# A change to a kernel

A Trainium2 kernel in raw Bass. Each change is traced through the code before it is run; then its result is given, and at the end why.

## The inputs

From the reference program:

~~~python
D_MODEL = 1024
BATCH = 1
SEQ = 1024
DEPTH = 1
N_MEM = 256
MLA_HEADS = 8
MLA_NOPE = 64
MLA_ROPE = 32
MLA_V = 64
MLA_Q_RANK = 256
MLA_KV_RANK = 128
MLA_WIDTH = MLA_HEADS * MLA_V
RET_HEADS = 4
RET_DK = 128
RET_DV = 128
RET_CHUNK = 128
RET_WIDTH = RET_HEADS * RET_DV
X_HEADS = 4
X_HEAD_DIM = D_MODEL // X_HEADS
D_FF = 2816
CONV_W = 3
Q_BLOCK = 128
ROPE_THETA = 10000.0
EPS = 1e-6
IN_WIDTH = MLA_Q_RANK + MLA_KV_RANK + MLA_ROPE + 2 * RET_HEADS * RET_DK + 2 * RET_WIDTH + 2 * D_MODEL
kernel_name = "hybrid_mla_retention_gated_block"
_drawn_inputs = setup_inputs
def setup_inputs(seed: int = 0) -> dict:
    key = jax.random.key(seed)
    ks = jax.random.split(key, 32)
    f32 = jnp.float32
    L = DEPTH
    def w(k, shape, fan_in):
        return jax.random.normal(k, shape, f32) * (fan_in ** -0.5)
    def gain(k, shape):
        return 1.0 + 0.05 * jax.random.normal(k, shape, f32)
    x = jax.random.normal(ks[0], (BATCH, SEQ, D_MODEL), f32)
    mem = jax.random.normal(ks[1], (BATCH, N_MEM, D_MODEL), f32)
    positions = jnp.broadcast_to(jnp.arange(SEQ, dtype=jnp.int32)[None, :], (BATCH, SEQ))
    return {
        "x": x,
        "mem": mem,
        "positions": positions,
        "g_mix": gain(ks[2], (L, D_MODEL)),
        "w_in": w(ks[3], (L, D_MODEL, IN_WIDTH), D_MODEL),
        "b_gate": 0.01 * jax.random.normal(ks[4], (L, 2 * D_MODEL), f32),
        "g_q_lat": gain(ks[5], (L, MLA_Q_RANK)),
        "w_uq": w(ks[6], (L, MLA_Q_RANK, MLA_HEADS * (MLA_NOPE + MLA_ROPE)), MLA_Q_RANK),
        "g_kv_lat": gain(ks[7], (L, MLA_KV_RANK)),
        "w_ukv": w(ks[8], (L, MLA_KV_RANK, MLA_HEADS * (MLA_NOPE + MLA_V)), MLA_KV_RANK),
        "w_proj_mla": w(ks[9], (L, MLA_WIDTH, D_MODEL), MLA_WIDTH),
        "g_ret": gain(ks[10], (L, RET_WIDTH)),
        "w_proj_ret": w(ks[11], (L, RET_WIDTH, D_MODEL), RET_WIDTH),
        "w_out": w(ks[12], (L, D_MODEL, D_MODEL), D_MODEL),
        "g_cross": gain(ks[13], (L, D_MODEL)),
        "g_mem": gain(ks[14], (L, D_MODEL)),
        "w_xq": w(ks[15], (L, D_MODEL, D_MODEL), D_MODEL),
        "w_xkv": w(ks[16], (L, D_MODEL, 2 * D_MODEL), D_MODEL),
        "w_xo": w(ks[17], (L, D_MODEL, D_MODEL), D_MODEL),
        "g_ffn": gain(ks[18], (L, D_MODEL)),
        "w_up": w(ks[19], (L, D_MODEL, 2 * D_FF), D_MODEL),
        "w_conv": w(ks[20], (L, CONV_W, 2 * D_FF), CONV_W),
        "b_conv": 0.01 * jax.random.normal(ks[21], (L, 2 * D_FF), f32),
        "w_down": w(ks[22], (L, D_FF, D_MODEL), D_FF),
        "g_final": gain(ks[23], (D_MODEL,)),
    }
def setup_inputs(seed=0):
    import zlib
    import numpy as np
    out = dict(_drawn_inputs(seed))
    spreads = {}
    factors = {'b_gate': 8.0,
     'g_q_lat': 8.0,
     'g_kv_lat': 8.0,
     'g_ret': 3.153,
     'g_cross': 8.0,
     'g_mem': 6.977,
     'b_conv': 51.949,
     'g_ffn': 8.0}
    for name, (base, spread) in spreads.items():
        noise = np.random.default_rng([zlib.crc32(name.encode()), seed]).standard_normal(out[name].shape)
        drawn = base * np.exp(spread * noise) if base else spread * noise
        out[name] = __import__('jax').numpy.asarray(drawn.astype(out[name].dtype))
    for name, factor in factors.items():
        out[name] = (out[name] * factor).astype(out[name].dtype)
    return out
~~~

## The kernel

This version passes the check below. Parts that the changes do not touch are left out, as marked.

~~~python
import numpy as np
import concourse.bass as bass
from concourse import mybir
from contextlib import ExitStack
D = 1024
T = 1024
P = 128
H2 = 512
KB = D // P
NT = T // P
CH = H2 // P
NMEM = 256
MB = NMEM // P
RH = 4
RDK = 128
MH = 8
NOPE, ROPE, DV = 64, 32, 64
# ... lines 18 to 22 left out
FB = FF // P
FGROUPS = (6, 6, 6, 4)
EPS = 1e-6
QORDER = (3, 2, 1, 0, 7, 6, 5, 4)
# ... lines 27 to 32 stand in the diff
PI = 3.1415925
TWO_PI_PARTS = (6.25, 0.033203125, -1.7821788787841797e-05, -5.2954e-10)
C_KV, C_KR = QR, QR + KVR
C_RQ = C_KR + ROPE
C_RK, C_RV, C_RG = C_RQ + RH * RDK, C_RQ + 2 * RH * RDK, C_RQ + 3 * RH * RDK
C_GA = C_RQ + 4 * RH * RDK
# ... lines 39 to 45 left out
SLAB0, FF_SLAB0 = starts((("ret", 4 * RH), ("ga", KB), ("gr", 2 * KB), ("lat", 4), ("mla", 4), ("mix", KB // 2),
                          ("out", KB), ("xq", KB), ("xkv", 2 * KB), ("xo", KB)))
NSLAB = FF_SLAB0 + sum(2 * g + KB for g in FGROUPS)
assert NSLAB % SLOTS == 0 and all(v % SLOTS == 0 for v in SLAB0.values())
USE0, FF_USE0 = starts((("ret", 4 * RH), ("ga", KB), ("gr", 2 * KB), ("lat", 4), ("qrow", NT), ("vrow", NT // 2),
                        ("xt", NT), ("mix", KB), ("out", KB), ("xq", KB), ("xkv", KB), ("xa", 2 * XH), ("xo", KB)))
FIN_USE0 = FF_USE0 + sum(2 * g + KB for g in FGROUPS)
# ... lines 53 to 57 left out
CN0, NCONST = starts((("ident", 128), ("tri", 128), ("mask", 128), ("ones", 128), ("inv", NF), ("xi", RH),
                      ("zeta", RH), ("ginv", RH), ("gC", RH), ("eps", 1)))
def build(nc, x, mem, pos, slabs, small, const, out):
# ... lines 61 to 75 left out
    with ctx:
# ... lines 77 to 93 left out
        amax, aneg, asum, ainv = (sb(n, [P, 2, CH]) for n in ("amax", "aneg", "asum", "ainv"))
        ps = ctx.enter_context(nc.psum_tensor("ps", [P, 8, H2], f32))
# ... lines 96 to 98 left out
        yth, ytl = place(64, [("yth", [P, RH, T], 1), ("ytl", [P, RH, T], 1)])
# ... lines 100 to 114 left out
        vrh, vrl, qrow, qr1, qr2 = place(0, [("vrh", [P, NT, MH * DV], 1), ("vrl", [P, NT, MH * DV], 1),
                                             ("qrow", [P, NT, MH * QK], 0), ("qr1", [P, MH, ROPE], 0),
                                             ("qr2", [P, MH, ROPE], 0)])
        mqh, mql, p0h = place(64, [("mqh", [P, 2, H2], 1), ("mql", [P, 2, H2], 1), ("p0h", [P, CH, H2], 1)])
        (p0l,) = place(56, [("p0l", [P, CH, H2], 1)])
        oT, prow, p1h, p1l = place(104, [("oT", [P, RH, T], 0), ("prow", [P, 2, T], 0),
                                         ("p1h", [P, NT, H2], 1), ("p1l", [P, NT, H2], 1)])
        oth, otl = place(32, [("oth", [P, RH, T], 1), ("otl", [P, RH, T], 1)])
# ... lines 123 to 150 left out
        ident = cn[:, CN0["ident"]:CN0["ident"] + P]
# ... lines 152 to 158 left out
        def blk(t, i, lo=0, hi=T):
            return t[:, i, lo:hi] if isinstance(i, int) else t[:, ds(i, 1), lo:hi].rearrange("p a n -> p (a n)")
        def half(b):
            return slice(b * H2, (b + 1) * H2)
# ... lines 163 to 167 left out
        S = {}
        for name in ("ld0 ld1 w_hi w_ready w_used par done0 done1 free0 free1 "
                     "x_ld0 x_ld1 x_ld2 x_ld3 x_ld4 x_ld5 x_ld6 x_ld7 x_sq x_std x_rs x_row xT_t xT_hi xT_lo "
                     "cst angs sinr sins "
                     "rows_qk rot_t rot t_qk qk_hi qk_lo kr_hi kr_lo rows_v v_hi v_lo s_t s_m s_hi s_lo kv_t r_st gn_rc "
# ... lines 173 to 180 stand in the diff
                     "c_y0 c_y c_s c_g c_hi c_lo c_zp o_y out_st0 out_st1").split():
            S[name] = sem(name)
        d_done, d_free = (S["done0"], S["done1"]), (S["free0"], S["free1"])
        block = ctx.enter_context(nc.Block())
# ... lines 185 to 202 left out
        def _(pool):
            def split(i, j):
# ... lines 205 to 209 left out
                pool.tensor_scalar(wh[:, j, :], raw[:, j % RAWS, :], 1.0, None, ALU.mult).then_inc(S["w_hi"], 1)
# ... lines 211 to 219 left out
        def _(pe):
# ... lines 221 to 313 left out
            def back_y(h, u):
# ... lines 315 to 317 left out
                for j in range(CH):
                    l = pe.transpose(ps[:, 7, j * P:(j + 1) * P], yn[:, j * P:(j + 1) * P], ident)
# ... lines 320 to 330 left out
            for j, pair in enumerate(between(0)):
                dense(j, j, j, KB, of(uh, ul), between=pair, freed=int(j > 0))
            with pe.Fori(1, RH) as h:
                for j, pair in enumerate(between(h)):
                    dense(j, 4 * h + j, 4 * h + j, KB, of(uh, ul), between=pair)
            for j, pair in enumerate(between(RH, last=True)):
# ... lines 337 to 340 left out
            pe.wait_ge(S["y_lo"], 2 * RH)
            with pe.Fori(0, KB // 2) as i:
                for j in range(4):
# ... lines 344 to 346 left out
                    else:
                        dense(j, s, u, RH, of(yth, ytl))
# ... lines 349 to 352 left out
            for t in range(NT):
                l = pe.transpose(ps[:, 7, t * ROPE:(t + 1) * ROPE], zkr[:, t * P:(t + 1) * P], ident[0:ROPE, 0:ROPE])
            l.then_inc(S["k_row"], 1)
            for n, (bank, f, l_) in enumerate(((2, True, False), (2, False, True), (4, True, True),
# ... lines 357 to 361 left out
            for b in range(2):
                for j in range(CH):
                    l = pe.transpose(ps[0:QK, 6 + b, j * P:(j + 1) * P], krow[:, CH * b + j, :], ident)
# ... lines 365 to 368 left out
            HW = MH // 2 * QK
# ... lines 370 to 379 left out
            for t in range(NT):
                b = t % 2
                pe.wait_ge(d_free[b], USE0["vrow"] + t // 2)
                l = mm3(ps[:, b, :], ckh[:, t * P:(t + 1) * P], ckl[:, t * P:(t + 1) * P], wh[:, 3, 0:MH * DV],
# ... lines 384 to 390 stand in the diff
                    pe.wait_ge(S["aux_lo"], x_)
                b = n % 2
                if n < 2:
                    l = mm3(ps[0:NOPE, 0, :], wh[:, 2, h * NOPE:(h + 1) * NOPE], wl[:, 2, h * NOPE:(h + 1) * NOPE],
                            ckh[:, half(b)], ckl[:, half(b)], True, True)
                else:
                    if h == 0 and n == 2:
                        pe.wait_ge(S["q_rope"], NT)
                    for j in range(CH):
                        l = pe.transpose(ps[0:QK, 0, j * P:(j + 1) * P], qrow[:, CH * b + j, h * QK:(h + 1) * QK],
                                         ident)
                        if (h, n, j) == (MH - 1, 2, 0):
                            l.then_inc(S["w_used"], 2)
                l.then_inc(S["aux_t"], 1)
            def m_scores(w):
# ... lines 406 to 412 stand in the diff
                q = slice(i % CH * P, (i % CH + 1) * P)
                for c in range(i // CH + 1):
                    n = min(CH, i + 1 - c * CH) * P
                    bank = 2 + 2 * (w % 2) + c
                    diag = c == i // CH
                    keys = slice(c * H2, c * H2 + n)
                    def mask(o=ps[:, bank, n - P:n]):
                        pe.matmul(o, ident_r[:, :], mask_r[:, :], start=False, stop=False, skip_group_check=True)
                    l = mm3(ps[:, bank, 0:n], mqh[0:QK, i // CH, q], mql[0:QK, i // CH, q], kbh[0:QK, p, keys],
                            kbl[0:QK, p, keys], True, True, extra=mask if diag else None)
# ... lines 423 to 429 stand in the diff
                    for c in range(CH * n, min(CH * (n + 1), i + 1)):
                        l = pe.transpose(ps[:, 6 + q % 2, (c % CH) * P:(c % CH + 1) * P],
                                         prow[:, w % 2, c * P:(c + 1) * P], ident)
                    l.then_inc(S["m_ptt"], 1)
            def m_pv(g):
                h, b = divmod(g, 2)
                pe.wait_ge(S["m_ptl"], PIECE0[CH * (g + 1)])
                if g == 0:
# ... lines 438 to 444 stand in the diff
                    qs = slice(max(0, c - CH * b) * P, H2)
                    vv, pp = ((vrh, ph), (vrh, pl), (vrl, ph))[n]
                    return pe.matmul(ps[:, 1, qs], vv[:, c, v], pp[:, c, qs], start=start, stop=stop,
                                     skip_group_check=True)
                one(0, 0, start=True)
                one(0, 1)
                for c in range(1, CH * (b + 1)):
# ... lines 452 to 457 stand in the diff
            m_scores(0)
            m_scores(1)
            for w in range(NW):
                h, r = divmod(w, NT)
                m_turn(w)
                if r in AUX_AT and h + 1 < MH:
                    aux(h + 1, AUX_AT[r])
                if w + 2 < NW:
                    m_scores(w + 2)
                if w and w % CH == 0:
                    m_pv(w // CH - 1)
            m_pv(2 * MH - 1)
# ... lines 470 to 486 stand in the diff
                          first=(m == 0), freed=int(j > 0))
            dense_late(0, SLAB0["out"], USE0["out"], KB, of(mih, mil),
                       lambda k, b: pe.wait_ge(S["mix_lo"], 2 * k + b + 1))
            for j in range(1, 4):
# ... lines 491 to 511 left out
            for n in range(KB // 2):
                for k in range(2):
                    for r in range(MB):
                        l = pe.transpose(ps[:, 4 + n, (2 * k + r) * P:(2 * k + r + 1) * P],
                                         mrow[:, r, (2 * n + k) * P:(2 * n + k + 1) * P], ident)
# ... lines 517 to 530 left out
            def value_rows(m, b):
                pe.wait_ge(d_free[b], USE0["xkv"] + (KB + m) // 2 + 1)
                at_least(pe, S["mv_l"], m)
                for r in range(MB):
                    l = pe.transpose(ps[:, 4, r * P:(r + 1) * P], vT[:, b, r * P:(r + 1) * P], ident)
# ... lines 536 to 542 left out
            def xa_s(v):
                j, b = divmod(v, 2)
                at_least(pe, S["xa_e"], v - 1)
                for t in range(CH):
                    bank = 2 + t // 2 if v % 2 == 0 else 4 + t // 2
                    c = (t % 2) * NMEM
                    q = slice(b * H2 + t * P, b * H2 + (t + 1) * P)
# ... lines 550 to 553 left out
            def xa_t(v):
                pe.wait_ge(S["xa_p"], v + 1)
                at_least(pe, S["xa_l"], v)
                for k in range(MB):
                    for t in range(CH):
                        l = pe.transpose(ps[:, 6 + k, t * P:(t + 1) * P], pr[:, v % 2, t, k * P:(k + 1) * P], ident)
# ... lines 560 to 628 left out
        def _(act):
            def copy(o, i, **kw):
                return act.activation(o, i, ACT.Copy, **kw)
# ... lines 632 to 642 left out
            for n in range(2 * KB):
                b, k = n // KB, n % KB
                act.wait_ge(S["xT_t"], n + 1)
                copy(uh[:, k, half(b)], ps[:, 2 + n % 6, :], scale=smc("g_mix", k)).then_inc(S["xT_hi"], 1)
# ... lines 647 to 650 left out
            def evac(h, j, b):
# ... lines 652 to 655 left out
                else:
                    copy((zq, zk, zv)[j][:, half(b)], ps[:, b, :]).then_inc(d_free[b], 1)
            def kr_hi(h, u):
                act.wait_ge(S["rot"], 2 * h + u + 1)
                copy(krh[:, :], rk[:, :]).then_inc(S["kr_hi"], 1)
            def qk_hi(h, u):
                act.wait_ge(S["t_qk"], 2 * h + u + 1)
                copy(qth[:, :], ps[:, 2, :])
                copy(kth[:, :], ps[:, 3, :]).then_inc(S["qk_hi"], 1)
            def v_hi(h, u):
                act.wait_ge(S["rows_v"], 2 * h + u + 1)
                copy(vh[:, :], ps[:, 4, :]).then_inc(S["v_hi"], 1)
            def s_hi(h, u):
                act.wait_ge(S["s_m"], 2 * h + u + 1)
                copy(sh[:, :], t2[:, :]).then_inc(S["s_hi"], 1)
            def r_hi(h, u):
                act.wait_ge(S["r_st"], (CH + 1) * (2 * h + u + 1))
                copy(rsh[:, :], rst[:, 0:CH, :].rearrange("p a n -> p (a n)")).then_inc(S["r_hi"], 1)
# ... lines 674 to 676 left out
            def y_hi(h, u):
                act.wait_ge(S["yg_done"], 2 * h + u + 1)
                apart(act, h)
                copy(blk(yth, h, u * H2, (u + 1) * H2), t1[:, :]).then_inc(S["y_hi"], 1)
# ... lines 681 to 706 left out
            with act.Fori(1, RH) as h:
# ... lines 708 to 718 left out
            order(RH, lambda j, b: gate_a(j, b, j % 2), last=True)
# ... lines 720 to 742 left out
            for j in range(4):
                for b in range(2):
                    act.wait_ge(d_done[b], USE0["lat"] + j + 1)
                    if j < 3:
                        copy(lz[:, j, half(b)], ps[:, b, :]).then_inc(d_free[b], 1)
                    else:
                        copy(zkr[:, half(b)], ps[0:ROPE, b, :]).then_inc(d_free[b], 1)
            for n in range(6):
                act.wait_ge(S["l_sq"], n + 1)
                at_least(act, S["l_ss"], n)
                copy(lsh[:, :], lsq[:, :]).then_inc(S["l_sh"], 1)
# ... lines 754 to 759 left out
            for n in range(6):
                b, j = divmod(n, 3)
                act.wait_ge(S["l_c"], n + 1)
                copy(cqh[:, j, half(b)] if j < 2 else ckh[:, half(b)], lz[:, j, half(b)]).then_inc(S["l_hi"], 1)
            R = slice(NOPE, QK)
            for b in range(2):
                act.wait_ge(S["k_T"], b + 1)
                for p in range(2):
                    copy(kbh[R, p, half(b)], ps[R, 6 + b, :]).then_inc(S["k_hi"], 1)
            HW = MH // 2 * QK
            for t in range(NT):
                for b in range(2):
                    act.wait_ge(d_done[b], USE0["qrow"] + t + 1)
                    copy(qrow[:, t, b * HW:(b + 1) * HW], ps[:, b, 0:HW]).then_inc(d_free[b], 1)
            for t in range(NT):
# ... lines 775 to 794 stand in the diff
            def m_exp(w):
                n = (UNITS[w][1] + 1) * P
                act.wait_ge(S["m_neg"], w + 1)
                if w >= 2:
                    act.wait_ge(S["m_ptt"], PIECE0[w - 1])
                act.activation(prow[:, w % 2, 0:n], s2(w)[:, 0:n], ACT.Exp, scale=QK ** -0.5,
                               bias=aneg[:, 0, w % 4:w % 4 + 1], accum_out=asum[:, 0, w % 4:w % 4 + 1]).then_inc(S["m_exp"], 1)
            def m_pth(w):
                i, g = UNITS[w][1], w // CH
                at_least(act, S["m_pv"], g - 1)
                for n in range(i // CH + 1):
                    q = PIECE0[w] + n
                    c0, c1 = CH * n, min(CH * (n + 1), i + 1)
                    act.wait_ge(S["m_ptt"], q + 1)
                    copy((p1h if g % 2 else p0h)[:, c0:c1, i % CH * P:(i % CH + 1) * P],
                         ps[:, 6 + q % 2, 0:(c1 - c0) * P].rearrange("p (a n) -> p a n", n=P)).then_inc(
                        S["m_pth"], 1)
            for n in range(4):
                aux_hi(0, n)
            NW = len(UNITS)
            m_exp(0)
            for w in range(NW):
                h, r = divmod(w, NT)
# ... lines 818 to 824 stand in the diff
                if h == MH - 1 and r < 4:
                    o_hi(r // 2, r % 2)
                if h == MH - 1 and r >= 6:
# ... lines 828 to 834 stand in the diff
                for b in range(2):
                    act.wait_ge(d_done[b], USE0["xt"] + t + 1)
                    copy(hT[:, CH * b:CH * (b + 1), t * P:(t + 1) * P],
                         ps[:, b, :].rearrange("p (a n) -> p a n", a=CH)).then_inc(d_free[b], 1)
# ... lines 839 to 845 left out
            for m in range(KB):
                for b in range(2):
                    act.wait_ge(S["mix_m"], 2 * m + b + 1)
                    copy(mih[:, m, half(b)], sab[:, m % 2, half(b)]).then_inc(S["mix_hi"], 1)
                if m + 2 < KB:
                    act.wait_ge(S["mix_lo"], 2 * m + 2)
# ... lines 852 to 854 left out
            def square(n, m, b, u, h_, sq_, gh=None, gname=None):
# ... lines 856 to 860 left out
                if gh is not None and b == 0:
                    copy(blk(gh, m, 0, H2), blk(h_, m, 0, H2), scale=smc(gname, m)).then_inc(S["o_gh"], 1)
            def acc_hi(n, acc_, ach_):
                act.wait_ge(S["o_ac"], 2 * KB * (n + 1))
                copy(ach_[:, :, :], acc_[:, :, :]).then_inc(S["ac_h"], 1)
# ... lines 866 to 878 left out
            for m in range(KB):
                copy(g1h[:, m, :], hT[:, m, H2:T], scale=smc("g_cross", m)).then_inc(S["g1_h"], 1)
# ... lines 881 to 890 left out
            with act.Fori(0, KB) as m:
                for b in range(2):
                    act.wait_ge(d_free[b], USE0["xq"] + m + 1)
                    apart(act, m)
                    copy(blk(xqh, m, b * H2, (b + 1) * H2), xf[:, b, :]).then_inc(S["xq_h"], 1)
            for k in range(KB):
                act.wait_ge(S["mm_t"], k // 2 + 1)
                c = (k % 2) * NMEM
                copy(mth[:, k, :], ps[:, 4 + k // 2, c:c + NMEM], scale=smc("g_mem", k)).then_inc(S["mm_hi"], 1)
            with act.Fori(0, KB // 2) as i:
                for b in range(2):
                    act.wait_ge(d_done[b], USE0["xkv"] + i + 1)
                    apart(act, i)
                    copy(blk(mkh, 2 * i + b, 0, NMEM), ps[:, b, 0:NMEM]).then_inc(S["kv_h"], 1)
# ... lines 905 to 908 left out
            for m in range(KB):
# ... lines 910 to 912 left out
                copy(vT[:, b, :], ps[:, b, 0:NMEM]).then_inc(d_free[b], 1)
# ... lines 914 to 924 left out
            def xa_hi(v):
                act.wait_ge(S["xa_t"], v + 1)
                copy(xph[:, v % 2, :], ps[:, 6:8, :].rearrange("p a n -> p (a n)")).then_inc(S["xa_h"], 1)
            def xo_hi(v):
                j, u = divmod(v, 2)
                for b in range(2):
                    act.wait_ge(d_done[b], USE0["xa"] + v + 1)
                    copy(xqh[:, 2 * j + b, half(u)], ps[:, b, :]).then_inc(S["xo_h"], 1)
# ... lines 933 to 950 left out
            for m in range(KB):
                copy(f1h[:, m, :], hF[:, m, H2:T], scale=smc("g_ffn", m)).then_inc(S["g1_h"], 1)
            rms(1, rbF)
            def channels(c, i, u):
                def tap(x_, b):
                    act.wait_ge(d_free[b], u + x_ + 1)
                    if not (isinstance(c, int) and c == 0):
                        act.wait_ge(S["c_lo"] if x_ else S["c_g"], 2 * c + b - 1)
                    y = yb if x_ else ya
                    apart(act, c)
                    act.activation(y[:, half(b)], z[:, 2 + b * H2:2 + (b + 1) * H2], ACT.Identity,
                                   scale=smc("cw2", c + FB * x_), bias=smc("b_conv", c + FB * x_)).then_inc(
# ... lines 963 to 970 left out
                for b in range(2):
                    act.wait_ge(S["c_g"], 2 * c + b + 1)
                    apart(act, i)
                    copy(blk(fah, i, b * H2, (b + 1) * H2), yb[:, half(b)]).then_inc(S["c_hi"], 1)
# ... lines 975 to 991 left out
            for t in range(NT):
# ... lines 993 to 995 left out
                copy(orows[:, t % 2, 0:H2], ps[:, 0, :], scale=rs8[:, t, 0:1]).then_inc(d_free[0], 1)
# ... lines 997 to 1002 left out
        def _(dve):
            def lo(o, full, h_):
                return dve.tensor_tensor(o, full, h_.bitcast(f32), ALU.subtract)
# ... lines 1006 to 1011 left out
            for b in range(2):
                c = slice(CH * b, CH * (b + 1))
                dve.wait_ge(S["x_std"], b + 1)
                dve.reciprocal(rst_x[:, c], rst_x[:, c]).then_inc(S["x_rs"], 1)
                dve.wait_ge(S["x_rs"], b + 1)
                for t in range(CH * b, CH * (b + 1)):
                    dve.tensor_scalar(xs[:, t, :], xs[:, t, :], rst_x[:, t:t + 1], None, ALU.mult).then_inc(
# ... lines 1019 to 1043 left out
            dve.tensor_scalar(kk[:, :, :], kk[:, :, :], -1.0, float(np.pi / 2), ALU.mult, ALU.add).then_inc(
                S["angs"], 1)
            def rotate(h, u):
# ... lines 1047 to 1054 left out
                for n, (bank, dst, f, ta, tb) in enumerate(((2, rq, "xi", t1, t2), (3, rk, "zeta", t3, t4))):
# ... lines 1056 to 1060 left out
                    stt(a_[:, 0], src[:, :, 0, :], g, co, ALU.mult, ALU.mult).then_inc(S["rot_t"], 1)
                    stt(b_[:, 0], src[:, :, 1, :], g, si, ALU.mult, ALU.mult).then_inc(S["rot_t"], 1)
                    stt(a_[:, 1], src[:, :, 1, :], g, co, ALU.mult, ALU.mult).then_inc(S["rot_t"], 1)
                    stt(b_[:, 1], src[:, :, 0, :], g, si, ALU.mult, ALU.mult).then_inc(S["rot_t"], 1)
# ... lines 1065 to 1068 left out
            def kr_lo(h, u):
                w = 2 * h + u
                dve.wait_ge(S["kr_hi"], w + 1)
                lo(krl[:, :], rk[:, :], krh[:, :]).then_inc(S["kr_lo"], 1)
            def qk_lo(h, u):
                dve.wait_ge(S["qk_hi"], 2 * h + u + 1)
                lo(qtl[:, :], ps[:, 2, :], qth[:, :])
                lo(ktl[:, :], ps[:, 3, :], kth[:, :]).then_inc(S["qk_lo"], 1)
            def v_lo(h, u):
                dve.wait_ge(S["v_hi"], 2 * h + u + 1)
                lo(vl[:, :], ps[:, 4, :], vh[:, :]).then_inc(S["v_lo"], 1)
            def mask_s(h, u):
                w = 2 * h + u
                dve.wait_ge(S["s_t"], w + 1)
                stt(t2[:, :].rearrange("p (a n) -> p a n", a=CH), ps[:, 5, :].rearrange("p (a n) -> p a n", a=CH),
                    cnc("ginv", h), tri.unsqueeze(1).to_broadcast([P, CH, P]), ALU.mult, ALU.mult).then_inc(S["s_m"], 1)
            def s_lo(h, u):
                dve.wait_ge(S["s_hi"], 2 * h + u + 1)
                lo(sl[:, :], t2[:, :], sh[:, :]).then_inc(S["s_lo"], 1)
# ... lines 1088 to 1099 left out
            def r_lo(h, u):
                dve.wait_ge(S["r_hi"], 2 * h + u + 1)
                lo(rsl[:, :], rst[:, 0:CH, :].rearrange("p a n -> p (a n)"), rsh[:, :]).then_inc(S["r_lo"], 1)
            def norm_y(h, u):
# ... lines 1104 to 1114 left out
                dve.reciprocal(rsd[:, 1, :], rsd[:, 0, :]).then_inc(S["gn_rc"], 1)
# ... lines 1116 to 1120 left out
            def gate_y(h, u):
# ... lines 1122 to 1125 left out
                stt(t1[:, :], ps[:, 7, :], smc("g_ret", h), sg[:, half(u)], ALU.mult, ALU.mult).then_inc(
                    S["yg_done"], 1)
                dve.wait_ge(S["y_hi"], w + 1)
                lo(blk(ytl, h, u * H2, (u + 1) * H2), t1[:, :], blk(yth, h, u * H2, (u + 1) * H2)).then_inc(
# ... lines 1130 to 1157 left out
            def mul_r(i, first):
                for p in range(2):
                    m = 2 * i + p
                    for b in range(2):
# ... lines 1162 to 1165 left out
                        dve.tensor_tensor(mxr[:, p, half(b)], ps[:, b, :], sig[:, p, half(b)],
                                          ALU.mult).then_inc(d_free[b], 1)
# ... lines 1168 to 1170 left out
            def sq_lat(n):
                b, j = divmod(n, 3)
                dve.wait_ge(d_free[b], USE0["lat"] + j + 1)
                at_least(dve, S["l_ss"], n)
                dve.tensor_tensor(lsq[:, :], lz[:, j, half(b)], lz[:, j, half(b)], ALU.mult).then_inc(S["l_sq"], 1)
                dve.wait_ge(S["l_sh"], n + 1)
                lo(lsl[:, :], lsq[:, :], lsh[:, :]).then_inc(S["l_sl"], 1)
# ... lines 1178 to 1187 left out
            for c in range(2):
                dve.tensor_tensor(k1[:, :, c, :], src[:, :, c, :], co, ALU.mult).then_inc(S["k_r1"], 1)
                dve.tensor_tensor(k2[:, :, c, :], src[:, :, 1 - c, :], si, ALU.mult).then_inc(S["k_r1"], 1)
# ... lines 1191 to 1197 left out
            dve.reciprocal(lr[:, :, :], lr[:, :, :]).then_inc(S["l_rc"], 1)
            dve.wait_ge(S["l_rc"], 1)
            for n in range(6):
                b, j = divmod(n, 3)
                z_ = lz[:, j, half(b)]
                g = smc("g_q_lat", j) if j < 2 else smc("g_kv_lat")
                stt(z_, z_, g, lr[:, j // 2, half(b)], ALU.mult, ALU.mult).then_inc(S["l_c"], 1)
            for n in range(6):
                b, j = divmod(n, 3)
                dve.wait_ge(S["l_hi"], n + 1)
                h_, l_ = (cqh[:, j, half(b)], cql[:, j, half(b)]) if j < 2 else (ckh[:, half(b)], ckl[:, half(b)])
                lo(l_, lz[:, j, half(b)], h_).then_inc(S["l_lo"], 1)
            R = slice(NOPE, QK)
            for b in range(2):
                dve.wait_ge(S["k_hi"], 2 * b + 2)
                for p in range(2):
                    lo(kbl[R, p, half(b)], ps[R, 6 + b, :], kbh[R, p, half(b)]).then_inc(S["k_lo"], 1)
            for t in range(NT):
                for b in range(2):
                    dve.wait_ge(d_free[b], USE0["qrow"] + t + 1)
                at_least(dve, S["q_rope"], t)
                q = qrow[:, t, :].rearrange("p (h n) -> p h n", h=MH)
                x1, x2 = q[:, :, NOPE:NOPE + R16], q[:, :, NOPE + R16:QK]
                co = cosT[:, t, R64:NF].unsqueeze(1).to_broadcast([P, MH, R16])
                si = sinT[:, t, R64:NF].unsqueeze(1).to_broadcast([P, MH, R16])
                dve.tensor_tensor(qr1[:, :, 0:R16], x1, co, ALU.mult).then_inc(S["q_r1"], 1)
                dve.tensor_tensor(qr1[:, :, R16:ROPE], x2, co, ALU.mult).then_inc(S["q_r1"], 1)
                dve.tensor_tensor(qr2[:, :, 0:R16], x2, si, ALU.mult).then_inc(S["q_r1"], 1)
                dve.tensor_tensor(qr2[:, :, R16:ROPE], x1, si, ALU.mult).then_inc(S["q_r1"], 1)
                dve.wait_ge(S["q_r1"], 4 * t + 4)
                dve.tensor_tensor(x1, qr1[:, :, 0:R16], qr2[:, :, 0:R16], ALU.subtract)
                dve.tensor_tensor(x2, qr1[:, :, R16:ROPE], qr2[:, :, R16:ROPE], ALU.add).then_inc(S["q_rope"], 1)
            for t in range(NT):
# ... lines 1231 to 1237 stand in the diff
                    lo(kbl[r, h % 2, half(b)], ps[r, 0, :], kbh[r, h % 2, half(b)]).then_inc(S["aux_lo"], 1)
# ... lines 1239 to 1246 stand in the diff
                dve.wait_ge(S["m_s"], w + 1)
                at_least(dve, S["m_exp"], w - 1)
                dve.tensor_reduce(amax[:, 0, w % 4:w % 4 + 1], ps[:, c:c + 2, :].rearrange("p a n -> p (a n)")[:, 0:n], AX.X,
                                  ALU.max).then_inc(S["m_mx"], 1)
                dve.wait_ge(S["m_mx"], w + 1)
                dve.tensor_scalar(aneg[:, 0, w % 4:w % 4 + 1], amax[:, 0, w % 4:w % 4 + 1], -QK ** -0.5, None, ALU.mult).then_inc(
                    S["m_neg"], 1)
            def m_ptl(w):
                i, g = UNITS[w][1], w // CH
                for n in range(i // CH + 1):
                    q = PIECE0[w] + n
                    c0, c1 = CH * n, min(CH * (n + 1), i + 1)
                    at = (slice(None), slice(c0, c1), slice(i % CH * P, (i % CH + 1) * P))
                    dve.wait_ge(S["m_pth"], q + 1)
                    lo((p1l if g % 2 else p0l)[at],
                       ps[:, 6 + q % 2, 0:(c1 - c0) * P].rearrange("p (a n) -> p a n", n=P),
# ... lines 1263 to 1273 stand in the diff
            m_max(0)
            m_max(1)
# ... lines 1276 to 1292 stand in the diff
                dve.wait_ge(S[f"sa_ld{m % 2}"], 16 * (m // 2 + 1))
                dve.wait_ge(S[f"mr_ld{m % 2}"], 16 * (m // 2 + 1))
                for b in range(2):
                    a_ = sab[:, m % 2, half(b)]
                    dve.wait_ge(d_done[b], USE0["mix"] + m + 1)
                    dve.tensor_tensor(a_, ps[:, b, :], a_, ALU.mult).then_inc(d_free[b], 1)
                    dve.wait_ge(d_free[b], USE0["mix"] + m + 1)
                    dve.tensor_tensor(a_, a_, mrb[:, m % 2, half(b)], ALU.add).then_inc(S["mix_m"], 1)
                    dve.wait_ge(S["mix_hi"], 2 * m + b + 1)
                    lo(mil[:, m, half(b)], a_, mih[:, m, half(b)]).then_inc(S["mix_lo"], 1)
            def resid(n, m, u, h_, res, acc_, sq_, gh=None, gl=None, gname=None):
                for b in range(2):
# ... lines 1305 to 1308 left out
                    if gh is not None and b == 0:
                        dve.wait_ge(S["o_gh"], KB * n + m + 1)
                        stt(blk(gl, m, 0, H2), hb, smc(gname, m), blk(gh, m, 0, H2).bitcast(f32), ALU.mult,
# ... lines 1312 to 1315 left out
            def acc_lo(n, acc_, ach_, acl_):
                dve.wait_ge(S["ac_h"], n + 1)
                lo(acl_[:, :, :], acc_[:, :, :], ach_[:, :, :]).then_inc(S["ac_l"], 1)
# ... lines 1319 to 1321 left out
            def g1_lo(n, h_, gh, gl, gname):
                for m in range(KB):
                    dve.wait_ge(S["g1_h"], KB * n + m + 1)
                    stt(gl[:, m, :], h_[:, m, H2:T], smc(gname, m), gh[:, m, :].bitcast(f32), ALU.mult,
# ... lines 1326 to 1336 left out
            dve.reciprocal(rbc[:, :, :], rbc[:, :, :]).then_inc(S["rb_r"], 1)
            dve.wait_ge(S["mm_st"], 1)
            dve.reciprocal(mst[:, 2, :], mst[:, 1, :]).then_inc(S["mm_rc"], 1)
            dve.wait_ge(S["mm_rc"], 1)
            for r in range(MB):
                dve.tensor_scalar(mrow[:, r, :], mrow[:, r, :], mst[:, 2, r:r + 1], None, ALU.mult).then_inc(
                    S["mm_n"], 1)
            dve.wait_ge(S["rb_r"], 1)
            with dve.Fori(0, KB) as m:
                for b in range(2):
                    dve.wait_ge(d_done[b], USE0["xq"] + m + 1)
                    dve.tensor_tensor(xf[:, b, :], ps[:, b, :], rbc[:, b, :], ALU.mult).then_inc(
                        d_free[b], 1)
                    dve.wait_ge(S["xq_h"], 2 * m + b + 1)
                    lo(blk(xql, m, b * H2, (b + 1) * H2), xf[:, b, :], blk(xqh, m, b * H2, (b + 1) * H2)).then_inc(
                        S["xq_l"], 1)
            for k in range(KB):
                dve.wait_ge(S["mm_hi"], 2 * (k // 2) + 2)
                c = (k % 2) * NMEM
                stt(mtl[:, k, :], ps[:, 4 + k // 2, c:c + NMEM], smc("g_mem", k), mth[:, k, :].bitcast(f32), ALU.mult,
                    ALU.subtract).then_inc(S["mm_lo"], 1)
            with dve.Fori(0, KB // 2) as i:
                for b in range(2):
                    dve.wait_ge(S["kv_h"], 2 * i + b + 1)
                    lo(blk(mkl, 2 * i + b, 0, NMEM), ps[:, b, 0:NMEM], blk(mkh, 2 * i + b, 0, NMEM)).then_inc(
# ... lines 1362 to 1368 left out
            def xa_max(v):
# ... lines 1370 to 1372 left out
                if v == 0:
                    dve.wait_ge(S["m_exp"], NW)
# ... lines 1375 to 1377 left out
                dve.tensor_scalar(aneg[:, v % 2, :], amax[:, v % 2, :], -XD ** -0.5, None, ALU.mult).then_inc(
                    S["xa_n"], 1)
            def xa_norm(v):
                dve.wait_ge(S["xa_e"], v + 1)
                dve.reciprocal(ainv[:, v % 2, :], asum[:, v % 2, :]).then_inc(S["xa_r"], 1)
# ... lines 1383 to 1387 left out
            def xa_lo(v):
                dve.wait_ge(S["xa_h"], v + 1)
                lo(xpl[:, v % 2, :], ps[:, 6:8, :].rearrange("p a n -> p (a n)"), xph[:, v % 2, :]).then_inc(
                    S["xa_l"], 1)
            def xo_lo(v):
                j, u = divmod(v, 2)
                for b in range(2):
                    dve.wait_ge(S["xo_h"], 2 * v + b + 1)
                    lo(xql[:, 2 * j + b, half(u)], ps[:, b, :], xqh[:, 2 * j + b, half(u)]).then_inc(
# ... lines 1397 to 1416 left out
            dve.reciprocal(rbF[:, :, :], rbF[:, :, :]).then_inc(S["rb_r"], 1)
# ... lines 1418 to 1420 left out
            def channels(c, i, u):
                def conv(x_, b):
                    q = 4 * c + 2 * x_ + b
                    y = (yb if x_ else ya)[:, half(b)]
                    dve.wait_ge(d_done[b], u + x_ + 1)
                    if x_ or b or not isinstance(c, int):
                        dve.wait_ge(S["c_y"], 2 * q)
                    dve.tensor_tensor(z[:, 2 + b * H2:2 + (b + 1) * H2], ps[:, b, :], rbF[:, b, :],
                                      ALU.mult).then_inc(d_free[b], 1)
                    dve.wait_ge(S["c_y0"], q + 1)
                    stt(y, z[:, 1 + b * H2:1 + (b + 1) * H2], smc("cw1", c + FB * x_), y, ALU.mult, ALU.add).then_inc(
                        S["c_y"], 1)
                    dve.wait_ge(S["c_y"], 2 * q + 1)
                    stt(y, z[:, b * H2:(b + 1) * H2], smc("cw0", c + FB * x_), y, ALU.mult, ALU.add).then_inc(
# ... lines 1435 to 1439 left out
                for b in range(2):
# ... lines 1441 to 1443 left out
                    dve.tensor_tensor(y, y, ya[:, half(b)], ALU.mult).then_inc(S["c_g"], 1)
                for b in range(2):
                    y = yb[:, half(b)]
                    dve.wait_ge(S["c_hi"], 2 * c + b + 1)
                    lo(blk(fal, i, b * H2, (b + 1) * H2), y, blk(fah, i, b * H2, (b + 1) * H2)).then_inc(S["c_lo"], 1)
# ... lines 1449 to 1469 left out
            dve.reciprocal(rs8[:, :, :], rs8[:, :, :]).then_inc(S["rb_r"], 1)
            dve.wait_ge(S["rb_r"], 3)
            for t in range(NT):
# ... lines 1473 to 1475 left out
                dve.tensor_scalar(orows[:, t % 2, H2:D], ps[:, 1, :], rs8[:, t, 0:1], None, ALU.mult).then_inc(
# ... lines 1477 to 1551 left out
~~~

## The check

Each version is built for the chip and then run in the instruction-level simulator with its race detector on. The run must end, and the outputs must be finite and agree with the reference within bounds. A version can fail by a data race, a semaphore race, a deadlock, NaN or inf, wrong values, a read of memory that it has not written, or a refusal by the build. The simulator fills memory that was never written with NaN and refuses most reads of bytes that still belong to an earlier tile. The race detector takes semaphore waits and drains, with what follows from them, as order. Queue order serves between TensorE's matmuls and transposes, except in the row-tile case below; on another engine it does not order a compute instruction's write after an earlier compute instruction's read, whatever the distance. It also counts as data races, when nothing orders them, two engines on one PSUM bank and 32-partition quadrant, reads included; two matmuls from different row tiles of one tiling mode into one bank and quadrant; and two Pool instructions in which different Q7 cores both read or both write the same 16 partitions, the cores being counted from each operand's start partition. A wait on an engine's compute instruction covers its earlier compute instructions. Most reads of SBUF or PSUM bytes last written under another tensor's name are refused, padding included.

## Change 1, to the kernel above

~~~diff
--- before.py
+++ after.py
@@ -27,6 +27,13 @@
 AUX_AT = {1: 0, 3: 1, 4: 2, 6: 3}
 UNITS = [(h, i) for h in range(MH) for i in QORDER]
 PIECE0 = [sum(i // CH + 1 for _, i in UNITS[:w]) for w in range(len(UNITS) + 1)]
+BANK0 = [("aux", 0, n) for n in range(4)]
+for _w in range(1, len(UNITS) + 1):
+    if _w < len(UNITS) and _w % NT in AUX_AT and _w // NT + 1 < MH:
+        BANK0.append(("aux", _w // NT + 1, AUX_AT[_w % NT]))
+    if _w % CH == 0:
+        BANK0.append(("sum", _w // CH - 1))
+USE_OF = {e: n for n, e in enumerate(BANK0)}
 SLOTS = 4
 RAWS = 2
 XR = 4
@@ -173,8 +180,8 @@
                      "r_hi r_lo y_t gn_st var std yn_done yT_t yg_done y_hi y_lo "
                      "g_st0 g_st1 m_st0 m_st1 "
                      "l_sq l_sh l_sl l_ss l_std l_rc l_c l_hi l_lo k_row k_r1 k_r2 k_T k_hi k_lo "
-                     "q_r1 q_rope v_evh aux_t aux_hi aux_lo m_s m_mx m_neg m_exp m_ptt m_pth m_ptl "
-                     "m_pv m_ri m_nrm m_o xt_ld0 xt_ld1 xt_ld2 xt_ld3 sa_ld0 sa_ld1 mr_ld0 mr_ld1 mix_m mix_hi mix_lo "
+                     "q_r1 q_rope v_evh o_hi o_lo aux_t aux_hi aux_lo m_s m_mx m_neg m_exp m_ptt m_pth m_ptl "
+                     "m_pv m_ri xt_ld0 xt_ld1 xt_ld2 xt_ld3 sa_ld0 sa_ld1 mr_ld0 mr_ld1 mix_m mix_hi mix_lo "
                      "o_gh o_gl o_sq o_ac o_z ac_h ac_l ss_t ss_s rb_r g1_h g1_l h_sp "
                      "xq_h xq_l mm_ld mm_sq mm_st mm_rc mm_n mm_t mm_hi mm_lo kv_h vT_t mv_h mv_l "
                      "xa_s xa_m xa_n xa_e xa_r xa_p xa_t xa_h xa_l xo_h hs_ld0 hs_ld1 "
@@ -384,7 +391,7 @@
                         wl[:, 3, 0:MH * DV], True, True, freed=(QB if t == 0 else 0))
                 l.then_inc(d_done[b], 1)
             def aux(h, n):
-                x_ = 4 * h + n
+                x_ = USE_OF["aux", h, n]
                 if x_ == 0:
                     pe.wait_ge(d_free[0], USE0["vrow"] + NT // 2)
                 else:
@@ -406,7 +413,7 @@
                 h, i = UNITS[w]
                 at_least(pe, S["m_exp"], w - 1)
                 if w % CH == 0:
-                    pe.wait_ge(S["aux_lo"], 4 * h + 3 + i // CH)
+                    pe.wait_ge(S["aux_lo"], USE_OF["aux", h, 2 + i // CH] + 1)
                     if w == 0:
                         pe.wait_ge(S["k_lo"], 4)
                 p = h % 2
@@ -423,7 +430,7 @@
                 l.then_inc(S["m_s"], 1)
             def m_turn(w):
                 i = UNITS[w][1]
-                pe.wait_ge(S["m_nrm"], w + 1)
+                pe.wait_ge(S["m_exp"], w + 1)
                 for n in range(i // CH + 1):
                     q = PIECE0[w] + n
                     at_least(pe, S["m_ptl"], q - 1)
@@ -438,7 +445,7 @@
                     for c in range(2):
                         pe.wait_ge(d_free[c], USE0["vrow"] + NT // 2)
                 else:
-                    pe.wait_ge(S["m_o"], g)
+                    pe.wait_ge(S["aux_lo"], USE_OF["sum", g - 1] + 1)
                 ph, pl = (p1h, p1l) if b else (p0h, p0l)
                 v = slice(h // 2 * P, (h // 2 + 1) * P)
                 def one(c, n, start=False, stop=False):
@@ -452,6 +459,12 @@
                     for n in range(3):
                         one(c, n)
                 one(0, 2, stop=True).then_inc(S["m_pv"], 1)
+                pe.wait_ge(S["m_ri"], CH * (g + 1))
+                pe.wait_ge(S["aux_lo"], USE_OF["sum", g])
+                for j in range(CH):
+                    t = UNITS[CH * g + j][1] % CH
+                    l = pe.transpose(ps[:, 0, t * P:(t + 1) * P], ainv[:, g % 2, j:j + 1].to_broadcast([P, P]), ident)
+                l.then_inc(S["aux_t"], 1)
             for n in range(4):
                 aux(0, n)
             NW = len(UNITS)
@@ -470,17 +483,15 @@
             for t in range(NT):
                 pe.wait_ge(S[f"xt_ld{t % XR}"], 16 * (t // XR + 1))
                 for b in range(2):
-                    if t == 0 and b == 0:
-                        pe.wait_ge(S["aux_lo"], 4 * MH)
-                    elif t == 0:
-                        pe.wait_ge(S["m_o"], 2 * MH)
+                    if t == 0:
+                        pe.wait_ge(S["aux_lo"], len(BANK0))
                     else:
                         pe.wait_ge(d_free[b], USE0["xt"] + t)
                     for j in range(CH):
                         k = CH * b + j
                         l = pe.transpose(ps[:, b, j * P:(j + 1) * P], xtile[:, t % XR, k * P:(k + 1) * P], ident)
                     l.then_inc(d_done[b], 1)
-            pe.wait_ge(S["aux_lo"], 4 * MH + 8)
+            pe.wait_ge(S["o_lo"], 2 * RH)
             for j in range(KB // 2):
                 for m in range(2):
                     dense(j, SLAB0["mix"] + j, USE0["mix"] + 2 * j + m, RH, of(oth, otl), width=2 * P, at=m * P,
@@ -775,20 +786,20 @@
                 act.wait_ge(d_done[t % 2], USE0["vrow"] + t // 2 + 1)
                 copy(vrh[:, t, :], ps[:, t % 2, :]).then_inc(S["v_evh"], 1)
             def aux_hi(h, n):
-                act.wait_ge(S["aux_t"], 4 * h + n + 1)
+                act.wait_ge(S["aux_t"], USE_OF["aux", h, n] + 1)
                 b = n % 2
                 if n < 2:
                     copy(kbh[0:NOPE, h % 2, half(b)], ps[0:NOPE, 0, :]).then_inc(S["aux_hi"], 1)
                 else:
                     copy(mqh[0:QK, b, :], ps[0:QK, 0, :]).then_inc(S["aux_hi"], 1)
-            def m_out(g):
+            def m_sum(g):
                 h, b = divmod(g, 2)
                 r = slice(h % 2 * DV, (h % 2 + 1) * DV)
-                act.wait_ge(S["m_pv"], g + 1)
-                copy(oT[r, h // 2, half(b)], ps[r, 1, :]).then_inc(S["m_o"], 1)
+                act.wait_ge(S["aux_t"], USE_OF["sum", g] + 1)
+                copy(oT[r, h // 2, half(b)], ps[r, 0, :]).then_inc(S["aux_hi"], 1)
             def o_hi(fb, b):
-                act.wait_ge(S["m_o"], 4 * fb + b + 3)
-                copy(oth[:, fb, half(b)], oT[:, fb, half(b)]).then_inc(S["aux_hi"], 1)
+                act.wait_ge(S["aux_lo"], USE_OF["sum", 4 * fb + 2 + b] + 1)
+                copy(oth[:, fb, half(b)], oT[:, fb, half(b)]).then_inc(S["o_hi"], 1)
             def s2(w):
                 c = 2 + 2 * (w % 2)
                 return ps[:, c:c + 2, :].rearrange("p a n -> p (a n)")
@@ -818,7 +829,7 @@
                 if w + 1 < NW:
                     m_exp(w + 1)
                 if w > CH and w % CH == 1:
-                    m_out(w // CH - 1)
+                    m_sum(w // CH - 1)
                 m_pth(w)
                 if r in AUX_AT and h + 1 < MH:
                     aux_hi(h + 1, AUX_AT[r])
@@ -828,7 +839,7 @@
                     o_hi(2, r - 6)
             for t in range(XR):
                 act.dma_start(xtile[:, t, :], x[t * P:(t + 1) * P, :]).then_inc(S[f"xt_ld{t}"], 16)
-            m_out(2 * MH - 1)
+            m_sum(2 * MH - 1)
             for b in range(2):
                 o_hi(3, b)
             for t in range(NT):
@@ -1231,7 +1242,7 @@
                 dve.wait_ge(S["v_evh"], t + 1)
                 lo(vrl[:, t, :], ps[:, t % 2, :], vrh[:, t, :]).then_inc(d_free[t % 2], 1)
             def aux_lo(h, n):
-                dve.wait_ge(S["aux_hi"], 4 * h + n + 1)
+                dve.wait_ge(S["aux_hi"], USE_OF["aux", h, n] + 1)
                 b = n % 2
                 r = slice(0, NOPE) if n < 2 else slice(0, QK)
                 if n < 2:
@@ -1239,8 +1250,8 @@
                 else:
                     lo(mql[r, b, :], ps[r, 0, :], mqh[r, b, :]).then_inc(S["aux_lo"], 1)
             def o_lo(fb, b):
-                dve.wait_ge(S["aux_hi"], 4 * MH + 2 * fb + b + 1)
-                lo(otl[:, fb, half(b)], oT[:, fb, half(b)], oth[:, fb, half(b)]).then_inc(S["aux_lo"], 1)
+                dve.wait_ge(S["o_hi"], 2 * fb + b + 1)
+                lo(otl[:, fb, half(b)], oT[:, fb, half(b)], oth[:, fb, half(b)]).then_inc(S["o_lo"], 1)
             def m_max(w):
                 n = (UNITS[w][1] + 1) * P
                 c = 2 + 2 * (w % 2)
@@ -1263,11 +1274,15 @@
                        (p1h if g % 2 else p0h)[at]).then_inc(S["m_ptl"], 1)
             def m_inv(w):
                 dve.wait_ge(S["m_exp"], w + 1)
-                dve.reciprocal(ainv[:, 0, w % 4:w % 4 + 1], asum[:, 0, w % 4:w % 4 + 1]).then_inc(S["m_ri"], 1)
-                dve.wait_ge(S["m_ri"], w + 1)
-                n = (UNITS[w][1] + 1) * P
-                dve.tensor_scalar(prow[:, w % 2, 0:n], prow[:, w % 2, 0:n], ainv[:, 0, w % 4:w % 4 + 1], None,
-                                  ALU.mult).then_inc(S["m_nrm"], 1)
+                dve.reciprocal(ainv[:, w // CH % 2, w % CH:w % CH + 1], asum[:, 0, w % CH:w % CH + 1]).then_inc(
+                    S["m_ri"], 1)
+            def m_out(g):
+                h, b = divmod(g, 2)
+                r = slice(h % 2 * DV, (h % 2 + 1) * DV)
+                o = oT[r, h // 2, half(b)]
+                dve.wait_ge(S["m_pv"], g + 1)
+                dve.wait_ge(S["aux_hi"], USE_OF["sum", g] + 1)
+                dve.tensor_tensor(o, ps[r, 1, :], o, ALU.mult).then_inc(S["aux_lo"], 1)
             for n in range(4):
                 aux_lo(0, n)
             NW = len(UNITS)
@@ -1276,17 +1291,20 @@
             m_inv(0)
             for w in range(NW):
                 h, r = divmod(w, NT)
-                if w + 1 < NW:
-                    m_inv(w + 1)
+                if w > CH and w % CH == 1:
+                    m_out(w // CH - 1)
                 m_ptl(w)
                 if r in AUX_AT and h + 1 < MH:
                     aux_lo(h + 1, AUX_AT[r])
                 if w + 2 < NW:
                     m_max(w + 2)
+                if w + 1 < NW:
+                    m_inv(w + 1)
                 if h == MH - 1 and r < 4:
                     o_lo(r // 2, r % 2)
                 if h == MH - 1 and r >= 6:
                     o_lo(2, r - 6)
+            m_out(2 * MH - 1)
             for b in range(2):
                 o_lo(3, b)
             for m in range(KB):
~~~

### Trace

1. Hunks in order.
- Host lists `BANK0` and `USE_OF`.
- `S`: `m_nrm`, `m_o` go; `o_hi`, `o_lo` come.
- PE `aux`: bank-0 wait index.
- `m_scores`: its `aux_lo` threshold.
- `m_turn`: waits `m_exp`, not `m_nrm`.
- `m_pv`: bank-1 wait, plus four transposes of `ainv` into bank 0.
- PE `xt` and `mix` waits.
- ACT: `aux_hi` index, `m_out` becomes `m_sum` (bank 0 to `oT`), `o_hi` uses its own semaphore; two call sites.
- DVE: `aux_lo` and `o_lo` indices; `m_inv` only takes the reciprocal, into `ainv[:, w//CH%2, w%CH]`; new `m_out` multiplies bank 1 into `oT`; the loop is reordered, with a final `m_out`.

2. `BANK0` by hand. Uses 0..3 are aux(0,0..3). `_w`=1: aux(1,0)=4; 3: aux(1,1)=5; 4: aux(1,2)=6, then sum 0=7; 6: aux(1,3)=8; 8: sum 1=9; 9: aux(2,0)=10; 12: aux(2,2)=12, sum 2=13; 60: sum 14=46; 64: sum 15=47. Length is 32+16=48. PE issues `aux` before `m_pv(w // CH - 1)` in a trip, and the last `m_pv` after the loop, so it agrees. ACT: trip 4 aux_hi(1,2), trip 5 `m_sum(0)`, trip 6 aux_hi(1,3), trip 9 `m_sum(1)` then aux_hi(2,0). DVE has the same sequence. Each of `aux_t`, `aux_hi`, `aux_lo` has one incrementing engine in list order, so no wait can be met by a foreign increment.

3. Does bank 0 ever have two users? `aux` use x waits `aux_lo` at x; the new transposes wait `pe.wait_ge(S["aux_lo"], USE_OF["sum", g])`. `m_out` increments `aux_lo` only after `aux_hi` at USE+1, hence after the ACT copy of bank 0. For aux(1,3), the wait for 8 includes `m_out(0)`. ACT and DVE read bank 0 one after the other. Closed.

4. Bank 1: `m_pv(g)` waits `aux_lo` at `USE_OF["sum", g - 1] + 1`, which is the increment of the DVE multiply reading bank 1. `m_out(g)` waits `m_pv` at g+1. After the loop `xt` waits 48 once per bank, covering `m_out(15)`. No overlap remains.

5. Could g=0 block for ever? PE trip 4: turn 4, aux(1,2), scores 6, `m_pv(0)`. It needs `m_ptl` through unit 3, `m_ri` at 4 (`m_inv(3)` is in DVE trip 2), and `aux_lo` at 7 (aux_lo(1,2), DVE trip 4). DVE trip 4's `m_ptl(4)` needs only ACT `m_pth(4)` and PE turn 4, already issued. DVE trip 5 opens with `m_out(0)`, needing ACT `m_sum(0)`, which stands behind `m_exp(6)`. That needs `m_max(6)`: DVE trip 4, with scores 6 ahead of `m_pv(0)` on PE. It also needs `m_ptt` for unit 4, from turn 4. All precede. PE trip 6 aux(1,3) waits for `m_out(0)`, which needs nothing later.

6. Middle trip 9: aux(2,0) needs `aux_lo` 10, from `m_out(1)` at the head of DVE trip 9. `m_sum(1)` needs `m_exp(10)`, whose scores and max are in trip 8. `m_scores(8)`, issued in trip 6, needs 7 (aux(1,2)); `m_scores(12)`, trip 10, needs 9 (aux(1,3)). End: `m_pv(15)` needs `aux_lo` 47, from `m_out(14)` in DVE trip 61, and `m_ri` 64 from trip 62. ACT issues `m_sum(15)` before `o_hi(3, b)`, and DVE `m_out(15)` before `o_lo(3, b)`. No cycle.

7. The removed `m_nrm` wait ordered other things. Can `m_exp(w)` overwrite `asum[w%4]` before `m_inv(w-4)` reads it? `m_exp(w)` waits `m_neg` at w+1, from DVE `m_max(w)` in trip w-2; `m_inv(w-4)` was in trip w-5. A wait on a compute instruction covers earlier compute instructions of that engine. The swap of `m_inv` and `m_max` moves it by less than that distance. `prow` is no longer touched by DVE; its overwrite waits `m_ptt` at `PIECE0[w - 1]`, meaning unit w-2 is transposed. `aneg` and `amax` keep the `m_exp` w-1 wait.

8. `ainv` slots: `m_inv(8)` rewrites slot 0 in DVE trip 7, while PE read slot 0 for g=0. `m_out(0)` in trip 5 waited `aux_hi`, thence `aux_t`, so the PE reads are over. Later `xa_norm` also writes `ainv`; DVE has by then passed `m_out(15)`, which gives the same chain for slot 1.

9. Values. The transpose of `ainv[:, g % 2, j:j+1].to_broadcast([P, P])` has in[k,m]=a[k], and the Trainium skill (TensorE, PE-mode transpose) gives `out = in.T @ identity`: out[m,n]=a[n]. Every partition holds the reciprocal of query n. Group 0: units i=3,2,1,0 give t=3,2,1,0; group 1: 7,6,5,4 give 3,2,1,0. These are the columns `i % CH * P` in which `m_pv` keeps those queries. The value rows r are the head's own half of the pair. (V^T p) times 1/sum per query equals the old normalisation; exp is at most 1 and sums are at least about 1, so the range is safe. The zero step is an element step along the partition, with partitions still from dim 0.

10. Operand legality: `m_out` has one PSUM and one SBUF input, both starting at r, fp32, output in SBUF. The Trainium skill (PSUM) allows VectorE one PSUM tensor input. The 512-column bank is filled by four 128-column transposes before ACT reads it. The transposes do not accumulate, and the bank-1 sum is in another bank.

11. `oT`: ACT writes, DVE multiplies in place after `aux_hi`, ACT `o_hi` waits `aux_lo` at `USE_OF["sum", 4fb+2+b] + 1`. fb=0,b=0 is g=2 (head 1), and order includes g=0. `o_lo` waits `o_hi`, itself after the multiply, so the DVE read after its own write is ordered. Counts 2fb+b+1 run 1..8, and PE waits 8.

12. Aliases: `otl` is 48–64 KiB and `p0l` 56–64. `o_lo(2,0)` in trip 62 writes 56 upward, after DVE `m_out(14)` in trip 61 waited `m_pv` 15, the last reader of `p0l`. `oth` covers part of `qrow`, last read for aux(7,3) in trip 54; ACT passed that `aux_t` before trip 56. The xtile DMAs follow `m_sum(14)`, whose `aux_t` covers `m_pv(14)`, and `m_pth(63)`: the same facts ACT held before. The placement of xtile is left out.

13. Forecast: no fault found. The riskiest new access is the transposes reading `ainv` and writing bank 0, closed by the `m_ri` wait at `CH * (g + 1)` and the `aux_lo` wait at `USE_OF["sum", g]`; slot reuse is closed by `m_out`'s `aux_hi` wait. The version should pass.

Verdict before the run: it passes the check (chance of passing: 88 in 100).

### Result

The version passed the check.

## Why change 1 passed

A near version failed with a data race:

~~~text
PsumBankConflict: PSUM bank conflict (core 0): Activation READ(ps) and the earlier PE WRITE(ps) both use PSUM bank 0, partitions 64-95, and nothing orders them: the earlier instruction is PE instruction #3816 and engine Activation is only synchronized with PE instructions through #3812.
Prior Instruction I-3478 :  PE Matmult out=[dt.float32@ps_set+384:[[4096, 128], [1, 128]]] in=[dt.float32@cn_set:[[609, 128], [1, 128]], dt.float32@xtile_set+384:[[4096, 128], [1, 128]]] start_tensor_calc=True stop_tensor_calc=True is_transpose=True tile_size=(128, 128) tile_position=(0, 0)  update:S[done0]++1
[cut]
~~~

From that version to this one:

~~~diff
--- before.py
+++ after.py
@@ -181,5 +181,5 @@
                      "g_st0 g_st1 m_st0 m_st1 "
                      "l_sq l_sh l_sl l_ss l_std l_rc l_c l_hi l_lo k_row k_r1 k_r2 k_T k_hi k_lo "
-                     "q_r1 q_rope v_evh o_hi aux_t aux_hi aux_lo m_s m_mx m_neg m_exp m_ptt m_pth m_ptl "
+                     "q_r1 q_rope v_evh o_hi o_lo aux_t aux_hi aux_lo m_s m_mx m_neg m_exp m_ptt m_pth m_ptl "
                      "m_pv m_ri xt_ld0 xt_ld1 xt_ld2 xt_ld3 sa_ld0 sa_ld1 mr_ld0 mr_ld1 mix_m mix_hi mix_lo "
                      "o_gh o_gl o_sq o_ac o_z ac_h ac_l ss_t ss_s rb_r g1_h g1_l h_sp "
@@ -492,5 +492,5 @@
                         l = pe.transpose(ps[:, b, j * P:(j + 1) * P], xtile[:, t % XR, k * P:(k + 1) * P], ident)
                     l.then_inc(d_done[b], 1)
-            pe.wait_ge(S["aux_lo"], len(BANK0) + 2 * RH)
+            pe.wait_ge(S["o_lo"], 2 * RH)
             for j in range(KB // 2):
                 for m in range(2):
@@ -1252,5 +1252,5 @@
             def o_lo(fb, b):
                 dve.wait_ge(S["o_hi"], 2 * fb + b + 1)
-                lo(otl[:, fb, half(b)], oT[:, fb, half(b)], oth[:, fb, half(b)]).then_inc(S["aux_lo"], 1)
+                lo(otl[:, fb, half(b)], oT[:, fb, half(b)], oth[:, fb, half(b)]).then_inc(S["o_lo"], 1)
             def m_max(w):
                 n = (UNITS[w][1] + 1) * P
~~~

Bank 0 carries 48 uses in one numbered sequence, and the bank 0 waits that hand it over read `aux_lo` as a count of finished uses. That meaning breaks if anything else raises `aux_lo`. Here `o_lo` raises its own semaphore, `.then_inc(S["o_lo"], 1)`, so `pe.wait_ge(S["aux_lo"], len(BANK0))` reaches 48 only with `m_out(15)`. That follows `aux_hi`, hence ACT's `m_sum(15)` copy of bank 0.

In the near version `o_lo` raised `aux_lo`. By the end of DVE's loop, `m_out(14)` made 47 and six `o_lo` calls (trips 56 to 59, 62, 63) made 53, so the wait for 48 could pass with `m_out(15)` still ahead. PE then transposed `xtile` into bank 0. The message names that write (`xtile_set+384`, `S[done0]++`, instruction #3816) against an Activation read on partitions 64-95. Activation knew PE only through #3812, four instructions earlier, as many as one `xt` bank takes. The read is likely `m_sum(15)`, whose rows for head 7 start at 64; the message prints only the PE side in full.

The rule comes from the message and the check, and the Trainium skill's PSUM page agrees: two engines on one bank and quadrant need an order. The near version on a chip: not run.

The trace in hindsight. The forecast was right. Step 2 decided it: "Each of `aux_t`, `aux_hi`, `aux_lo` has one incrementing engine in list order", with 48 uses and sum 14=46, sum 15=47, all of which recount correctly. Steps 3 and 4 follow the handover of banks 0 and 1 to the wait for 48. Step 12 left the placement of `xtile` open because its line is left out; the pass shows no fault there in the simulator. The trace checked `o_lo` for its place after `m_out(15)` in step 6, its counts, 1 to 8, and its read of `oT` in step 11, and its aliases in step 12; it did not say that keeping it off `aux_lo` protects the wait for 48.

To carry over. When waits use a semaphore's value as an index into a list of buffer uses, check that every increment of it belongs to an entry of that list and comes in list order; an extra increment on the same engine lets a later wait pass early.
